# A change to a kernel

A Trainium2 kernel in raw Bass. Each change is traced through the code before it is run; then its result is given, and at the end why.

## The inputs

From the reference program:

~~~python
D_MODEL = 1024
BATCH = 1
SEQ = 128
DEPTH = 2
DEC_BATCH = 1
DEC_SEQ = 512
PAST_LEN = 128
GRID_W = 64
H_A = 6
DA = 32
V_A = 2 * DA
W_B = 256
CONV_W = 3
H_C = 6
NOPE_C = 64
ROPE_C = 32
QK_C = NOPE_C + ROPE_C
V_C = 64
Q_RANK = 192
KV_RANK = 128
IN_COLS = 2 * H_A * 2 * DA + H_A * V_A + 3 * W_B + Q_RANK + KV_RANK + ROPE_C
MIX_W = H_A * V_A + W_B + H_C * V_C
D_FF = 2816
N_EXPERTS = 8
TOP_K = 2
MOE_FF = 1024
N_DENSE = (DEPTH + 1) // 2
N_MOE = DEPTH // 2
ROPE_THETA = 10000.0
Q_BLOCK = 128
EPS = 1e-6
F32 = jnp.float32
kernel_name = 'hybrid_diffattn_shortconv_mla_denoise_step'
~~~

The reference program's inputs, by name, type and shape:

~~~text
x_prompt: float32 [1, 128, 1024]
x_sample: float32 [1, 512, 1024]
cache_diff_k: float32 [1, 2, 128, 6, 2, 32]
cache_diff_v: float32 [1, 2, 128, 6, 64]
cache_mla_ckv: float32 [1, 2, 128, 128]
cache_mla_krope: float32 [1, 2, 128, 32]
c: float32 [1, 1024]
c_ctx: float32 [1024]
w_ada: float32 [2, 1024, 6144]
b_ada: float32 [2, 6144]
norm_mix: float32 [2, 1024]
norm_ffn: float32 [2, 1024]
w_in: float32 [2, 1024, 2272]
qnorm_a: float32 [2, 32]
knorm_a: float32 [2, 32]
lambda_q1: float32 [2, 32]
lambda_k1: float32 [2, 32]
lambda_q2: float32 [2, 32]
lambda_k2: float32 [2, 32]
subln_a: float32 [2, 64]
conv_w: float32 [2, 3, 256]
conv_b: float32 [2, 256]
norm_qa: float32 [2, 192]
w_qb: float32 [2, 192, 576]
norm_kva: float32 [2, 128]
w_kb: float32 [2, 128, 384]
w_vb: float32 [2, 128, 384]
qnorm_c: float32 [2, 96]
knorm_c: float32 [2, 96]
w_out: float32 [2, 1024, 1024]
ffn_w_gate: float32 [1, 1024, 2816]
ffn_w_up: float32 [1, 1024, 2816]
ffn_w_down: float32 [1, 2816, 1024]
router_w: float32 [1, 1024, 8]
moe_w_gate: float32 [1, 8, 1024, 1024]
moe_w_up: float32 [1, 8, 1024, 1024]
moe_w_down: float32 [1, 8, 1024, 1024]
~~~

## The kernel

This version passes the check below. Parts that the changes do not touch are left out, as marked.

~~~python
import math
from contextlib import ExitStack
import numpy as np
import concourse.bass as bass
from concourse import mybir
P = 128
D_MODEL, KC = 1024, 8
CTX, LAT = 128, 512
TOK = CTX + LAT
NT = TOK // P
HALF = TOK // 2
DEPTH = 2
HEADS = 6
DA, VA_W = 32, 64
NOPE, ROPE_W = 64, 32
QK = NOPE + ROPE_W
Q_RANK, KV_RANK = 192, 128
QR = Q_RANK // 2
A_W = HEADS * 2 * DA
W_B = 256
C_W = Q_RANK + KV_RANK + ROPE_W
IN_COLS = 3 * A_W + 3 * W_B + C_W
B_COL = 3 * A_W
C_COL = B_COL + 3 * W_B
D_FF, EXPERTS, MOE_FF = 2816, 8, 1024
GRID_W = 64
EPS = 1e-6
KEYS = 5 * P
KT_TILES = 6
RAW_SLOTS = 4
UNIT = 2048
ADA_COLS = UNIT // KC
ADA_UNITS = 6 * D_MODEL // ADA_COLS
N_ADA = DEPTH * ADA_UNITS
U_CONV, U_QKV, U_LATENT, U_OUT, U_FFN = 0, 3, 11, 12, 16
# ... lines 36 to 39 left out
FFN_UNITS = [DENSE_ROUNDS * ROUND + 2 * TAIL_PAIRS + 4, EXPERTS * ROUND]
LAYER_U = [0, U_FFN + FFN_UNITS[0]]
SMALL_W = HEADS * QK * 2 + 2 * A_W
R_MIX, R_FFN, R_BADA, R_CW, R_CB, R_QA, N_ROWS = 0, 8, 16, 64, 70, 72, 74
# ... lines 44 to 49 stand in the diff
    for v in range(u):
        r = v - LAYER_U[1] if v >= LAYER_U[1] else v
# ... lines 52 to 57 stand in the diff
    def then(self, instruction):
        self.n += 1
        instruction.then_inc(self.sem, 1)
        self.engine.wait_ge(self.sem, self.n + self.offset)
    def begin(self, offset):
        self.start, self.offset = self.n, offset
        return self.n
    def end(self, start, per, trips):
        assert self.n - start == per, (self.n - start, per)
        self.n, self.offset = start + per * trips, 0
def trunk_program(nc, I, O):
    f32, f32r = mybir.dt.float32, mybir.dt.float32r
    ALU, ACT, AX = mybir.AluOpType, mybir.ActivationFunctionType, mybir.AxisListType
    nc_base = (nc.sbuf_base + 31) // 32 * 32
    ctx = ExitStack()
    with ctx:
        def at(name, shape, offset, dt=f32):
            return nc.alloc_sbuf_tensor_at(name, shape, dt, offset=nc_base + offset)
        OFF_X, OFF_RAW, OFF_SPLIT, OFF_H = 0, 20480, 53248, 86016
        OFF_R = OFF_H + 40960
        OFF_QC, OFF_E, OFF_OB = OFF_R + 35328, OFF_R + 46848, OFF_R + 62208
        OFF_U = OFF_R + 67328
        OFF_CN = OFF_U + 3200
        OFF_S = OFF_R + 77568
        xT = at("xT", [P, KC, TOK], OFF_X)
        raw = [at(f"raw{i}", [P, UNIT], OFF_RAW + i * UNIT * 4) for i in range(RAW_SLOTS)]
# ... lines 84 to 90 stand in the diff
        CKT = [at(f"CKT{i}", [P, 2, P], OFF_CT + 3072 * i + 2048, f32r) for i in range(2)]
# ... lines 92 to 106 stand in the diff
        sqn = at("sqn", [P, HEADS * QK], OFF_U)
        CC = at("CC", [P, KV_RANK + ROPE_W], OFF_U + 2560)
# ... lines 109 to 119 stand in the diff
        AT = at("AT", [P, 2, TOK], OFF_R + 66560)
        RW = at("RW", [P, KC * EXPERTS], OFF_R + 71680)
        RWS = at("RWS", [P, 2, KC * EXPERTS], OFF_R + 71936, f32r)
# ... lines 123 to 133 left out
        def small(name, width, dt=f32):
            t = at(name, [P, width], s_off[0], dt)
            s_off[0] += -(-width * 4 // 32) * 32
            return t
        ident, ones = small("ident", P), small("ones", P)
        MOD = small("MOD", DEPTH * 48 * 2)[:, :].rearrange("p (l m v) -> p l m v", l=DEPTH, v=2)
        GS = small("GS", DEPTH * 2 * KC * 2)[:, :].rearrange("p (l n k v) -> p l n k v", l=DEPTH, n=2, v=2)
        VEC = small("VEC", DEPTH * N_ROWS)[:, :].rearrange("p (l r) -> p l r", l=DEPTH)
        ROPE = small("ROPE", 4 * 64)[:, :].rearrange("p (t s d) -> p t s d", t=4, s=2)
        GR = small("GR", DEPTH * G_W)[:, :].rearrange("p (l g) -> p l g", l=DEPTH)
        CSIL = small("CSIL", 2 * KC)[:, :].rearrange("p (v k) -> p k v", v=2)
        LAM, LTMP = small("LAM", DEPTH), small("LTMP", DEPTH * 2)
# ... lines 146 to 164 stand in the diff
        S = {n: ctx.enter_context(nc.semaphore(n)) for n in names}
        raw_ready = [ctx.enter_context(nc.semaphore(f"raw_ready{i}")) for i in range(RAW_SLOTS)]
        set_free = [S["setA_free"], S["setB_free"]]
        block = ctx.enter_context(nc.Block())
# ... lines 169 to 273 left out
        def _(pool):
# ... lines 275 to 313 left out
                nc.gpsimd.tensor_tensor(tail, tail, scratch, ALU.add).then_inc(S["roped"], 1)
            pool.wait_ge(S["setup_done"], 1)
            pool.wait_ge(S["iota_ready"], 8)
            stores = 0
            for l in range(DEPTH):
                for m in range(2 * NT):
                    g, t = m // NT, m % NT
                    buf = QA if g == 0 else KA
                    pool.wait_ge(S["normed"], l * 21 + m + 1)
                    gain_rope(l, buf[:, t, :].rearrange("p (g d) -> p g d", d=DA), t, 2 * HEADS, DA,
                              (G_QA, G_KA)[g], rope_a[:, :].rearrange("p (g d) -> p g d", d=DA), t > 0)
                    if g == 1 and t == 0:
                        pool.wait_ge(S["roped"], l * 21 + NT + 1)
# ... lines 327 to 345 stand in the diff
                stores += 32
                tiles = [(i % 2, i // 2) for i in range(2 * NT)] + [(1, NT)]
                for i, (k, t) in enumerate(tiles):
# ... lines 349 to 354 stand in the diff
                    gain = GR[:, l, G_SUB:G_SUB + VA_W].unsqueeze(1).broadcast_to([P, HEADS, VA_W])
                    nc.gpsimd.tensor_tensor(v, v, gain, ALU.mult).then_inc(S["subln_gained"], 1)
            for t in range(NT):
                pool.wait_ge(S["y_storedA"], t + 1)
                pool.wait_ge(S["y_storedB"], t + 1)
                dst = O["y_prompt"][0] if t == 0 else O["y_sample"][0, (t - 1) * P:t * P]
                pool.dma_start(dst, xn[:, t, :]).then_inc(S["stores"], 16)
                stores += 16
            pool.wait_ge(S["stores"], stores)
# ... lines 364 to 370 left out
        def mixer_act(A, act, l, base, split_hi, squares, nsq, root):
            act.wait_ge(S["unit_used"], base + 1)
            A.copy(UU[:, :, :].rearrange("p c (h n) -> p (c h) n", h=2), PS[:, 0:4, 0:HALF]).then_inc(S["setA_free"], 1)
# ... lines 374 to 376 left out
            act.wait_ge(set_free[0], products_before(base, 0) + 2)
            if l:
# ... lines 379 to 385 stand in the diff
            for g in range(4):
                split_hi(base + U_QKV + 2 * g + 2)
                for t in range(NT):
                    m = g * NT + t
                    if t < NT - 1:
# ... lines 391 to 397 stand in the diff
                        squares(dst, A_W).then_inc(S["nsq_ready"], 1)
                        nsq[0] += 1
# ... lines 400 to 405 left out
            act.wait_ge(S["proj_free"], l * 20 + 20)
            for t in range(NT):
                ssq = SSC[:, 2 * (t % 2):2 * (t % 2) + 2]
                squares(CN[:, t, 0:Q_RANK], Q_RANK, accum=ssq[:, 0:1]).then_inc(S["act"], 1)
                act.wait_ge(S["act"], 3 * (l * NT + t) + 1)
                A.activation(sqn[:, 0:KV_RANK], CN[:, t, Q_RANK:Q_RANK + KV_RANK], ACT.Square,
                             accum_out=ssq[:, 1:2]).then_inc(S["act"], 1)
                act.wait_ge(S["act"], 3 * (l * NT + t) + 2)
                A.activation(ssq[:, 0:1], ssq[:, 0:1], ACT.Identity, bias=eps[:, :], scale=1.0 / Q_RANK)
                A.activation(ssq[:, 1:2], ssq[:, 1:2], ACT.Identity, bias=eps[:, :], scale=1.0 / KV_RANK).then_inc(
                    S["act"], 1)
                act.wait_ge(S["act"], 3 * (l * NT + t) + 3)
# ... lines 418 to 425 stand in the diff
                if t < NT:
                    for j in range(2):
                        A.activation(CQT[t % 2][:, 0, j, :], bank[0:QR, j * P:(j + 1) * P], ACT.Identity,
                                     scale=VEC[0:QR, l, R_QA + j:R_QA + j + 1])
                A.copy(CKT[t % 2][:, 0, :], bank[:, 2 * P:3 * P]).then_inc(S["ct_hi"], 1)
            turned_hi(0)
            for t in range(KT_TILES):
                if t + 1 < KT_TILES:
                    turned_hi(t + 1)
                act.wait_ge(S["lat_ready"], l * KT_TILES + t + 1)
                if t < NT:
                    A.copy(QC[:, t, :, :].rearrange("p h d -> p (h d)").rearrange("p (a n) -> p a n", a=2),
                           PS[:, 2:4, 0:288]).then_inc(S["lat_q"], 1)
# ... lines 439 to 445 stand in the diff
                    nsq[0] += 1
                act.wait_ge(S["lat_k"], l * KT_TILES + t + 1)
                squares(KCn[:, t, :, :], HEADS * QK, HEADS).then_inc(S["nsq_ready"], 1)
                nsq[0] += 1
# ... lines 450 to 509 stand in the diff
            for t in range(NT):
                squares(QA[:, t, :], A_W).then_inc(S["nsq_ready"], 1)
# ... lines 512 to 634 left out
        def mixer_dve(V, dve, ch, l, base, split_lo, sums, finish, refine, nsq):
# ... lines 636 to 657 left out
            def turned_lo(t):
                dve.wait_ge(S["ct_hi"], l * KT_TILES + t + 1)
                bank = PS[:, t % 2, :]
# ... lines 661 to 665 left out
                V.tensor_tensor(CKT[t % 2][:, 1, :], bank[:, 2 * P:3 * P], CKT[t % 2][:, 0, :].bitcast(f32),
                                ALU.subtract).then_inc(S["ct_lo"], 1)
            turned_lo(0)
# ... lines 669 to 677 stand in the diff
                sums(HEADS, QK, (S["normed"], n))
# ... lines 679 to 753 stand in the diff
            V.tensor_tensor(MIX[:, 1, 3:5, :], CONV[:, :, :], MIX[:, 0, 3:5, :].bitcast(f32), ALU.subtract).then_inc(
                S["conv_lo"], 1)
            for t in range(NT + 1):
                if t < NT:
                    sums(HEADS, VA_W, (S["subln_done"], l * NT + t - 1) if t > 1 else (S["normed"], (l + 1) * 21))
                if t:
                    finish(QA[:, t - 1, :].rearrange("p (h e) -> p h e", e=VA_W)).then_inc(S["subln_done"], 1)
# ... lines 761 to 831 left out
        def _(dve):
# ... lines 833 to 859 left out
            V.tensor_reduce(LTMP[:, :].rearrange("p (l i) -> p l i", l=DEPTH), LB[:, :, 0:4:2, :], op=ALU.add,
                            axis=AX.X).then_inc(S["lam_summed"], 1)
# ... lines 862 to 865 left out
            dve.wait_ge(S["lam_exp"], 1)
            for l in range(DEPTH):
                l_init = 0.8 - 0.6 * math.exp(-0.3 * l)
                ch.then(V.tensor_tensor(LAM[:, l:l + 1], LTMP[:, 2 * l + 1:2 * l + 2], LTMP[:, 2 * l:2 * l + 1],
                                        ALU.subtract))
# ... lines 871 to 880 stand in the diff
                    ins = V.tensor_tensor(GS[:, l, norm, :, :], GS[:, l, norm, :, :], g, ALU.mult)
                    if l == 1 and norm == 1:
                        ins.then_inc(S["mod_ready"], 1)
                    else:
                        ch.then(ins)
            dve.wait_ge(S["mod_ready"], 1)
# ... lines 887 to 903 left out
                V.tensor_scalar(s_, s_, 1.0 / d, EPS, ALU.mult, ALU.add).then_inc(S["nsq_used"], 1)
# ... lines 905 to 988 left out
        def mixer_pe(T, pe, l, base, turn, product):
# ... lines 990 to 1014 left out
            def turn_c(t):
# ... lines 1016 to 1025 left out
                turn(PS[:, t % 2, 2 * P:3 * P], kv).then_inc(S["ct_turned"], 1)
            pe.wait_ge(S["split_lo"], base + U_LATENT + 1)
            qw = HEADS * QK
            passes = ((0, 0), (1, 0), (0, 1))
            turn_c(0)
            for t in range(KT_TILES):
                if t + 1 < KT_TILES:
                    turn_c(t + 1)
# ... lines 1034 to 1040 stand in the diff
                            for a, w in passes:
                                T.matmul(PS[:, 2 + hf, 0:288], CQT[t % 2][:, a, j, :],
                                         WL[0:QR, w, j * qw + hf * 288:j * qw + (hf + 1) * 288],
                                         start=(j == 0 and a == 0 and w == 0), stop=(j == 1 and w == 1))
                for i in range(2):
                    for a, w in passes:
                        ins = T.matmul(PS[:, 4 + i, 0:A_W], CKT[t % 2][:, a, :],
                                       WL[:, w, 2 * qw + i * A_W:2 * qw + (i + 1) * A_W],
                                       start=(a == 0 and w == 0), stop=(w == 1))
# ... lines 1050 to 1132 stand in the diff
                if i == 0:
                    pe.wait_ge(S["subln_gained"], l * NT + t + 1)
                if w >= 2:
                    pe.wait_ge(S["mix_lo"], l * 10 + w - 1)
                for c in range(3):
                    src = QA[:, t, c * P:(c + 1) * P] if i == 0 else OC[:, t, c * P:(c + 1) * P]
# ... lines 1139 to 1183 left out
        def _(pe):
            T = nc.tensor
            def turn(out, in_):
                return T.transpose(out, in_, ident[0:in_.shape[0], 0:in_.shape[0]])
# ... lines 1188 to 1208 left out
            pe.wait_ge(S["small_loaded"], 16 * (2 + 6 * DEPTH))
            for l in range(DEPTH):
                turn(PS[:, 2, l * P:(l + 1) * P], VR[:, l, :])
# ... lines 1212 to 1229 stand in the diff
                    q = 2 * l + norm
                    for kc in range(KC):
# ... lines 1232 to 1269 left out
def kernel(**inputs):
# ... lines 1271 to 1273 left out
    arrays, I, O = {}, {}, {}
# ... lines 1275 to 1277 left out
        I[name] = nc.dram_tensor("in_" + name, a.shape, mybir.dt.from_np(a.dtype), kind="ExternalInput").ap()
    table = rope_table()
    arrays["in_rope"] = table
    I["rope"] = nc.dram_tensor("in_rope", table.shape, mybir.dt.float32, kind="ExternalInput").ap()
    for name, shape in _OUTPUTS:
        O[name] = nc.dram_tensor("out_" + name, shape, mybir.dt.float32, kind="ExternalOutput").ap()
# ... lines 1284 to 1286 left out
~~~

## The check

Each version is built for the chip and then run in the instruction-level simulator with its race detector on. The run must end, and the outputs must be finite and agree with the reference within bounds. A version can fail by a data race, a semaphore race, a deadlock, NaN or inf, wrong values, a read of memory that it has not written, or a refusal by the build. The simulator fills memory that was never written with NaN and refuses most reads of bytes that still belong to an earlier tile.

## Change 1, to the kernel above

~~~diff
--- before.py
+++ after.py
@@ -44,6 +44,10 @@
 G_QA, G_KA, G_SUB, G_KV, G_QC, G_KC, G_W = 0, 32, 64, 128, 256, 352, 448
 M_SHIFT1, M_SCALE1, M_GATE1, M_SHIFT2, M_SCALE2, M_GATE2 = 0, 8, 16, 24, 32, 40
 NORMS = 31
+ITEMS = 2 * HEADS * NT
+A_ITEMS = HEADS * NT
+SCORES = 3 * HEADS * NT
+TURNS = 9 * HEADS
 TILE_ORDER = [1, 2, 3, 4, 0]
 def products_before(u, parity=None):
     n = 0
@@ -52,6 +56,21 @@
         if (r < U_QKV or r >= U_OUT) and (parity is None or v % 2 == parity):
             n += 1
     return n
+def score_of(j, c):
+    return 2 * j + c if j < A_ITEMS else A_ITEMS + j
+def comps_of(j):
+    return 2 if j < A_ITEMS else 1
+def groups_of(h):
+    return 6 if h < HEADS else 3
+def groups_before(h):
+    return 6 * min(h, HEADS) + 3 * max(h - HEADS, 0)
+def groups_at(k, place):
+    if k < 0 or k % NT > 2 or k // NT + 1 >= 2 * HEADS:
+        return None
+    h = k // NT + 1
+    if groups_of(h) == 6:
+        return h, 2 * (k % NT) + place
+    return (h, k % NT) if place == 0 else None
 class Chain:
     def __init__(self, engine, sem):
         self.engine, self.sem, self.n, self.offset = engine, sem, 0, 0
@@ -84,7 +103,8 @@
         split = [at(f"split{i}", [P, 2, UNIT], OFF_SPLIT + i * UNIT * 8, f32r) for i in range(2)]
         H = at("H", [P, 2, KC, TOK], OFF_H, f32r)
         MIX = at("MIX", [P, 2, KC, TOK], OFF_H, f32r)
-        VC = at("VC", [P, KT_TILES, 2, A_W], OFF_H, f32r)
+        VC = at("VC", [P, KT_TILES, A_W], OFF_H)
+        PT = [at(f"PT{i}", [P, KEYS], OFF_H + 9216 + 2560 * i) for i in range(2)]
         KCn = at("KCn", [P, KT_TILES, HEADS, QK], OFF_H + 18432)
         OFF_CT = OFF_H + 32256
         CQT = [at(f"CQT{i}", [QR, 2, 2, P], OFF_CT + 3072 * i, f32r) for i in range(2)]
@@ -92,15 +112,12 @@
         rope_c = at("rope_c", [P, HEADS, ROPE_W], OFF_CT + 6144)
         QA = at("QA", [P, NT, A_W], OFF_R)
         KA = at("KA", [P, KT_TILES, A_W], OFF_R + 7680)
-        VA = at("VA", [P, KT_TILES, 2, A_W], OFF_R + 16896, f32r)
-        rope_a = at("rope_a", [P, A_W], OFF_R + 16896)
+        VA = at("VA", [P, KT_TILES, A_W], OFF_R + 16896)
+        rope_a = at("rope_a", [P, A_W], OFF_R + 26112)
         QC = at("QC", [P, NT, HEADS, QK], OFF_QC)
         OC = at("OC", [P, NT, HEADS * QK], OFF_QC)[:, :, 0:A_W]
-        VN = at("VN", [P, KT_TILES, A_W], OFF_QC)
         WL = at("WL", [P, 2, SMALL_W], OFF_E, f32r)
-        E = at("E", [P, 2, 2, KEYS], OFF_E)
-        PTH = at("PTH", [P, KEYS], OFF_E + 10240, f32r)
-        PTL = at("PTL", [P, KEYS], OFF_E + 12800, f32r)
+        E = at("E", [P, 3, 2, KEYS], OFF_E)
         CONV = at("CONV", [P, 2, TOK], OFF_OB)
         UU = at("UU", [P, 2, TOK], OFF_U)
         rstdT = at("rstdT", [P, TOK], OFF_U)
@@ -109,11 +126,10 @@
         HM = at("HM", [P, 2, TOK], OFF_U + 5120)
         CN = at("CN", [P, NT, C_W], OFF_CN)
         KS = at("KS", [P, KT_TILES, 2, 4, DA], OFF_U)
-        CS = at("CS", [P, NT + KT_TILES, QK], OFF_U)
         QT = [at(f"QT{s}", [P, 2, TOK], OFF_SPLIT + s * 16384, f32r) for s in range(2)]
         KT = [at(f"KT{s}", [P, 2, KT_TILES * P], OFF_SPLIT + s * 16384 + 5120, f32r) for s in range(2)]
         QS = [at(f"QS{s}", [P, NT, 2, 4, DA], OFF_SPLIT + s * 16384 + 11264) for s in range(2)]
-        LT = [at(f"LT{s}", [QK, 2, (NT + KT_TILES) * P], OFF_SPLIT + s * 16384, f32r) for s in range(2)]
+        LT = [at(f"LT{s}", [QK, (NT + KT_TILES) * P], OFF_SPLIT + s * 16384) for s in range(2)]
         ACTB = at("ACTB", [P, 2, KC, TOK], OFF_R, f32r)
         COMB = at("COMB", [P, EXPERTS, TOK], OFF_R + 40960)
         SG = at("SG", [P, 2, TOK], OFF_R + 61440)
@@ -146,19 +162,18 @@
         SS, SSC = small("SS", 24), small("SSC", 4)
         RT, RTC = small("RT", 24), small("RTC", 4)
         NT_ = small("NT_", 24)
-        NM, SM, RC, CNEG = small("NM", 4), small("SM", 4), small("RC", 4), small("CNEG", 2)
+        NM, SM, RC, CNEG = small("NM", 6), small("SM", 6), small("RC", 6), small("CNEG", 3)
         iota8, eps = small("iota8", 8), small("eps", 1)
         assert nc_base + s_off[0] <= nc.sbuf_usable_end, (nc_base + s_off[0], nc.sbuf_usable_end)
         PS = ctx.enter_context(nc.psum_tensor("PS", [P, 8, 512], f32))
         PSF = PS[:, :, :].rearrange("p b n -> p (b n)")
         names = ("const_ready small_loaded x_loaded x_turned x_stored vec_turned vec_stored silu_c "
-                 "ada_used mod_ready lam_in lam_summed lam_exp setup_done "
+                 "ada_used ada_out mod_ready lam_in lam_summed lam_exp setup_done "
                  "split_hi split_lo unit_used sq_ready sq_used hm_ready h_hi h_lo "
                  "setA_free setB_free proj_ready proj_free "
-                 "nsq_ready nsq_used root_ready x_root eps_ready normed roped v_split cache_loaded stores "
-                 "ct_turned ct_hi ct_lo lat_ready lat_q lat_k v_lo subln_gained "
-                 "stack_hi stack_lo turned turnA turnB scored max_ready exp_ready w_ready pt_ready "
-                 "pt_hi pt_lo o_ready o_stored lstack_q lstack_k lturned lt_hi lt_lo "
+                 "nsq_ready nsq_used root_ready x_root eps_ready normed roped cache_loaded stores "
+                 "ct_turned ct_hi ct_lo lat_ready lat_q lat_k subln_gained "
+                 "stacked turned turn_out scored max_ready exp_ready w_ready pt_ready pt_out o_ready o_stored "
                  "subln_done mix_turned mix_hi mix_lo conv_hi conv_lo act_ready act_hi act_lo "
                  "router_loaded router_hi router_lo logits_ready top_ready top_exp comb_ready comb_turned comb_stored "
                  "y_turned y_storedA y_storedB dve act pool iota_ready").split()
@@ -327,19 +342,9 @@
                         pool.dma_start(O["new_diff_k"][0, l].rearrange("s h c d -> s (h c d)"),
                                        KA[:, 0, :]).then_inc(S["stores"], 16)
                         stores += 16
-                pool.wait_ge(S["roped"], l * 21 + 2 * NT)
-                pool.wait_ge(S["cache_loaded"], (l + 1) * 64)
-                for t in range(KT_TILES):
-                    if t < NT:
-                        pool.wait_ge(S["proj_free"], l * 20 + 2 * NT + t + 1)
-                    if t == 0:
-                        pool.dma_start(O["new_diff_v"][0, l].rearrange("s h e -> s (h e)"),
-                                       VN[:, 0, :]).then_inc(S["stores"], 16)
-                        stores += 16
-                    ch.then(nc.gpsimd.tensor_copy(VA[:, t, 0, :], VN[:, t, :]))
-                    nc.gpsimd.tensor_tensor(VA[:, t, 1, :], VN[:, t, :], VA[:, t, 0, :].bitcast(f32),
-                                            ALU.subtract).then_inc(S["v_split"], 1)
-                pool.wait_ge(S["stores"], stores)
+                pool.wait_ge(S["proj_free"], l * 20 + 2 * NT + 1)
+                pool.dma_start(O["new_diff_v"][0, l].rearrange("s h e -> s (h e)"), VA[:, 0, :]).then_inc(S["stores"], 16)
+                stores += 16
                 pool.wait_ge(S["nsq_used"], l * NORMS + 2 * NT + 1)
                 pool.dma_start(O["new_mla_ckv"][0, l], CN[:, 0, Q_RANK:Q_RANK + KV_RANK]).then_inc(S["stores"], 16)
                 pool.dma_start(O["new_mla_krope"][0, l], CN[:, 0, Q_RANK + KV_RANK:C_W]).then_inc(S["stores"], 16)
@@ -349,6 +354,22 @@
                     pool.wait_ge(S["normed"], l * 21 + 2 * NT + i + 1)
                     gain_rope(l, KCn[:, t, :, :] if k else QC[:, t, :, :], t, HEADS, QK, G_KC if k else G_QC,
                               rope_c[:, :, :], 0 < t < 5)
+                pool.wait_ge(S["roped"], (l + 1) * 21)
+                pool.wait_ge(S["cache_loaded"], (l + 1) * 64)
+                pool.wait_ge(S["unit_used"], LAYER_U[l] + U_LATENT + 1)
+                pool.wait_ge(S["lat_k"], (l + 1) * KT_TILES)
+                pool.wait_ge(S["stores"], stores)
+                for h in range(HEADS):
+                    if h:
+                        pool.wait_ge(S["turned"], l * TURNS + 6 * h)
+                    for buf, stack, hi, lo in ((QA, QS[h % 2], (0, 2), (1, 3)), (KA, KS, (0, 1), (2, 3))):
+                        src = buf[:, :, h * 2 * DA:(h + 1) * 2 * DA].rearrange("p t (c d) -> p t c d", c=2)
+                        nc.gpsimd.tensor_copy(stack[:, :, :, hi[1], :].bitcast(f32r), src)
+                        ch.then(nc.gpsimd.tensor_copy(stack[:, :, :, hi[0], :].bitcast(f32r), src))
+                        for row in lo:
+                            ins = nc.gpsimd.tensor_tensor(stack[:, :, :, row, :].bitcast(f32r), src, stack[:, :, :, 0, :],
+                                                          ALU.subtract)
+                    ins.then_inc(S["stacked"], 1)
                 for t in range(NT):
                     pool.wait_ge(S["subln_done"], l * NT + t + 1)
                     v = QA[:, t, :].rearrange("p (h e) -> p h e", e=VA_W)
@@ -379,7 +400,7 @@
                 act.wait_ge(S["stores"], l * 64)
             act.dma_start(KA[:, 5, :], I["cache_diff_k"][0, l].rearrange("s h c d -> s (h c d)")).then_inc(
                 S["cache_loaded"], 16)
-            act.dma_start(VN[:, 5, :], I["cache_diff_v"][0, l].rearrange("s h e -> s (h e)")).then_inc(
+            act.dma_start(VA[:, 5, :], I["cache_diff_v"][0, l].rearrange("s h e -> s (h e)")).then_inc(
                 S["cache_loaded"], 16)
             act.dma_start(CC[:, 0:KV_RANK], I["cache_mla_ckv"][0, l]).then_inc(S["cache_loaded"], 16)
             act.dma_start(CC[:, KV_RANK:], I["cache_mla_krope"][0, l]).then_inc(S["cache_loaded"], 16)
@@ -391,7 +412,7 @@
                         act.wait_ge(S["proj_ready"], l * 16 + g * (NT - 1) + t + 1)
                     else:
                         act.wait_ge(S["unit_used"], base + U_QKV + 2 * g + 2)
-                    dst, w = ((QA[:, t, :], A_W), (KA[:, t, :], A_W), (VN[:, t, :], A_W), (CN[:, t, :], C_W))[g]
+                    dst, w = ((QA[:, t, :], A_W), (KA[:, t, :], A_W), (VA[:, t, :], A_W), (CN[:, t, :], C_W))[g]
                     A.copy(dst, PS[:, m % 8, 0:w]).then_inc(S["proj_free"], 1)
                     if g < 2:
                         act.wait_ge(S["proj_free"], l * 20 + m + 1)
@@ -418,8 +439,6 @@
                 A.activation(RTC[:, 2 * (t % 2):2 * (t % 2) + 2], ssq, ACT.Sqrt).then_inc(S["nsq_ready"], 1)
                 nsq[0] += 1
             act.wait_ge(S["unit_used"], base + U_LATENT)
-            act.wait_ge(S["stores"], l * 64 + 32)
-            act.wait_ge(S["v_split"], 6 * (l + 1))
             def turned_hi(t):
                 act.wait_ge(S["ct_turned"], l * KT_TILES + t + 1)
                 bank = PS[:, t % 2, :]
@@ -439,7 +458,7 @@
                 rope = CN[:, t, Q_RANK + KV_RANK:C_W] if t < NT else CC[:, KV_RANK:]
                 A.copy(KCn[:, t, :, NOPE:QK], rope.unsqueeze(1).broadcast_to([P, HEADS, ROPE_W]))
                 A.copy(KCn[:, t, :, 0:NOPE], PS[:, 4, 0:A_W].rearrange("p (h d) -> p h d", h=HEADS))
-                A.copy(VC[:, t, 0, :], PS[:, 5, 0:A_W]).then_inc(S["lat_k"], 1)
+                A.copy(VC[:, t, :], PS[:, 5, 0:A_W]).then_inc(S["lat_k"], 1)
                 if t < NT:
                     act.wait_ge(S["lat_q"], l * NT + t + 1)
                     squares(QC[:, t, :, :], HEADS * QK, HEADS).then_inc(S["nsq_ready"], 1)
@@ -450,60 +469,41 @@
                 if t < NT:
                     root(HEADS, QK)
                 root(HEADS, QK)
-            act.wait_ge(S["roped"], (l + 1) * 21)
-            act.wait_ge(S["cache_loaded"], (l + 1) * 64)
-            act.wait_ge(S["stores"], (l + 1) * 64)
-            def head_items(comps, head, item0, score0):
-                def exps(ti):
-                    par = (head + ti) % 2
-                    cols = KEYS if TILE_ORDER[ti] else P
-                    for c in range(comps):
-                        slot = c if comps == 2 else par
-                        act.wait_ge(S["max_ready"], score0 + comps * ti + c + 1)
-                        out = E[:, par, c, 0:cols]
+            def turn_out(h, g):
+                act.wait_ge(S["turned"], l * TURNS + groups_before(h) + g + 1)
+                s = h % 2
+                if h < HEADS:
+                    dst = (QT[s] if g < 3 else KT[s])[:, :, :].rearrange("p c n -> p (c n)")
+                    first, end = 512 * (g % 3), (2 * TOK if g < 3 else 12 * P)
+                else:
+                    dst, first, end = LT[s], 512 * g, 11 * P
+                n = min(512, end - first)
+                A.copy(dst[:, first:first + n], PS[0:dst.shape[0], 1, 0:n]).then_inc(S["turn_out"], 1)
+            for g in range(6):
+                turn_out(0, g)
+            for k in range(-2, ITEMS):
+                if k + 2 < ITEMS:
+                    j = k + 2
+                    cols = KEYS if TILE_ORDER[j % NT] else P
+                    for c in range(comps_of(j)):
+                        n = score_of(j, c)
+                        bank, m = 2 + 2 * (n % 2), 2 * (j % 3) + c
+                        act.wait_ge(S["max_ready"], l * SCORES + n + 1)
+                        out = E[:, j % 3, c, 0:cols]
                         if cols == KEYS:
-                            src, out = PS[:, 2 + 2 * slot:4 + 2 * slot, 0:HALF], out.rearrange("p (a n) -> p a n", a=2)
+                            src, out = PS[:, bank:bank + 2, 0:HALF], out.rearrange("p (a n) -> p a n", a=2)
                         else:
-                            src = PS[:, 2 + 2 * slot, 0:P]
-                        A.activation(out, src, ACT.Exp, bias=NM[:, 2 * par + c:2 * par + c + 1],
-                                     accum_out=SM[:, 2 * par + c:2 * par + c + 1]).then_inc(S["exp_ready"], 1)
-                exps(0)
-                for ti in range(NT):
-                    if ti + 1 < NT:
-                        exps(ti + 1)
-                    cols = KEYS if TILE_ORDER[ti] else P
-                    act.wait_ge(S["pt_ready"], item0 + ti + 1)
-                    if ti:
-                        act.wait_ge(S["o_ready"], item0 + ti)
-                    A.copy(PTH[:, 0:cols], PSF[:, 3072:3072 + cols]).then_inc(S["pt_hi"], 1)
-            with act.Fori(0, HEADS // 2) as i:
-                for s in range(2):
-                    h = i * 2 + s
-                    item0 = h * NT + l * 60
-                    for buf, stack, rows in ((QA, QS[s], (0, 2)), (KA, KS, (0, 1))):
-                        src = buf[:, :, bass.ds(h * 2 * DA, 2 * DA)].rearrange("p t (c d) -> p t c d", c=2)
-                        for row in rows:
-                            ins = A.copy(stack[:, :, :, row, :].bitcast(f32r), src)
-                    ins.then_inc(S["stack_hi"], 1)
-                    for g in (0, 2, 4):
-                        act.wait_ge(S["turned"], h * 6 + l * 36 + g + 1)
-                        dst = (QT[s] if g < 3 else KT[s])[:, :, :].rearrange("p c n -> p (c n)")
-                        first = 512 * (g % 3)
-                        n = min(512, (2 * TOK if g < 3 else 12 * P) - first)
-                        A.copy(dst[:, first:first + n], PS[:, 0, 0:n]).then_inc(S["turnA"], 1)
-                    head_items(2, s, item0, h * 10 + l * 90)
-            with act.Fori(0, HEADS // 2) as i:
-                for s in range(2):
-                    h = i * 2 + s
-                    item0 = h * NT + l * 60 + 30
-                    act.wait_ge(S["o_ready"], item0)
-                    A.copy(CS[:, 0:NT, :], QC[:, :, bass.ds(h, 1), :].rearrange("p t a d -> p t (a d)")).then_inc(
-                        S["lstack_q"], 1)
-                    for g in range(3):
-                        act.wait_ge(S["lturned"], h * 3 + l * 18 + g + 1)
-                        n = min(512, 11 * P - 512 * g)
-                        A.copy(LT[s][:, 0, 512 * g:512 * g + n], PS[0:QK, g % 2, 0:n]).then_inc(S["lt_hi"], 1)
-                    head_items(1, s, item0, h * NT + l * 90 + 60)
+                            src = PS[:, bank, 0:P]
+                        A.activation(out, src, ACT.Exp, bias=NM[:, m:m + 1], accum_out=SM[:, m:m + 1]).then_inc(
+                            S["exp_ready"], 1)
+                if (hg := groups_at(k, 0)) is not None:
+                    turn_out(*hg)
+                if k >= 0:
+                    cols = KEYS if TILE_ORDER[k % NT] else P
+                    act.wait_ge(S["pt_ready"], l * ITEMS + k + 1)
+                    A.copy(PT[k % 2][:, 0:cols], PSF[:, 3072:3072 + cols]).then_inc(S["pt_out"], 1)
+                if (hg := groups_at(k, 1)) is not None:
+                    turn_out(*hg)
             act.wait_ge(S["o_stored"], (l + 1) * 60)
             split_hi(base + U_OUT)
             A.copy(MIX[:, 0, 3:5, :], CONV[:, :, :]).then_inc(S["conv_hi"], 1)
@@ -669,9 +669,6 @@
             for t in range(KT_TILES):
                 if t + 1 < KT_TILES:
                     turned_lo(t + 1)
-                dve.wait_ge(S["lat_k"], l * KT_TILES + t + 1)
-                V.tensor_tensor(VC[:, t, 1, :], PS[:, 5, 0:A_W], VC[:, t, 0, :].bitcast(f32), ALU.subtract).then_inc(
-                    S["v_lo"], 1)
                 n = l * 21 + 2 * NT + 2 * t
                 if t < NT:
                     sums(HEADS, QK, (S["normed"], n))
@@ -679,75 +676,40 @@
                 if t < NT:
                     finish(QC[:, t, :, :]).then_inc(S["normed"], 1)
                 finish(KCn[:, t, :, :]).then_inc(S["normed"], 1)
-            def head_items(comps, head, item0, score0, store):
-                def maxima(ti):
-                    par = (head + ti) % 2
-                    for c in range(comps):
-                        slot = c if comps == 2 else par
-                        dve.wait_ge(S["scored"], score0 + comps * ti + c + 1)
-                        if TILE_ORDER[ti]:
-                            src, ax = PS[:, 2 + 2 * slot:4 + 2 * slot, 0:HALF], AX.XY
+            for k in range(-2, ITEMS + 1):
+                if k + 2 < ITEMS:
+                    j = k + 2
+                    for c in range(comps_of(j)):
+                        n = score_of(j, c)
+                        bank, m = 2 + 2 * (n % 2), 2 * (j % 3) + c
+                        dve.wait_ge(S["scored"], l * SCORES + n + 1)
+                        if TILE_ORDER[j % NT]:
+                            src, ax = PS[:, bank:bank + 2, 0:HALF], AX.XY
                         else:
-                            src, ax = PS[:, 2 + 2 * slot, 0:P], AX.X
-                        V.tensor_reduce(NM[:, 2 * par + c:2 * par + c + 1], src, op=ALU.max, axis=ax,
-                                        negate=True).then_inc(S["max_ready"], 1)
-                maxima(0)
-                for ti in range(NT):
-                    if ti + 1 < NT:
-                        maxima(ti + 1)
-                    par = (head + ti) % 2
-                    cols = KEYS if TILE_ORDER[ti] else P
-                    dve.wait_ge(S["exp_ready"], score0 + comps * (ti + 1))
-                    ch.then(V.reciprocal(RC[:, 2 * par:2 * par + comps], SM[:, 2 * par:2 * par + comps]))
-                    if comps == 2:
-                        ch.then(V.tensor_scalar(CNEG[:, par:par + 1], RC[:, 2 * par + 1:2 * par + 2],
-                                                SM[:, 2 * par:2 * par + 1], LAM[:, l:l + 1], ALU.mult, ALU.mult))
-                        V.scalar_tensor_tensor(out=E[:, par, 0, 0:cols], in0=E[:, par, 1, 0:cols],
-                                               scalar=CNEG[:, par:par + 1], in1=E[:, par, 0, 0:cols],
+                            src, ax = PS[:, bank, 0:P], AX.X
+                        V.tensor_reduce(NM[:, m:m + 1], src, op=ALU.max, axis=ax, negate=True).then_inc(
+                            S["max_ready"], 1)
+                if 0 <= k + 1 < ITEMS:
+                    j = k + 1
+                    m, cols = 2 * (j % 3), KEYS if TILE_ORDER[j % NT] else P
+                    dve.wait_ge(S["exp_ready"], l * SCORES + score_of(j, comps_of(j) - 1) + 1)
+                    if j >= 3:
+                        dve.wait_ge(S["o_stored"], l * ITEMS + j - 2)
+                    n = comps_of(j)
+                    ch.then(V.reciprocal(RC[:, m:m + n], SM[:, m:m + n]))
+                    if n == 2:
+                        ch.then(V.tensor_scalar(CNEG[:, j % 3:j % 3 + 1], RC[:, m + 1:m + 2], SM[:, m:m + 1],
+                                                LAM[:, l:l + 1], ALU.mult, ALU.mult))
+                        V.scalar_tensor_tensor(out=E[:, j % 3, 0, 0:cols], in0=E[:, j % 3, 1, 0:cols],
+                                               scalar=CNEG[:, j % 3:j % 3 + 1], in1=E[:, j % 3, 0, 0:cols],
                                                op0=ALU.mult, op1=ALU.add).then_inc(S["w_ready"], 1)
-                    dve.wait_ge(S["pt_hi"], item0 + ti + 1)
-                    V.tensor_tensor(PTL[:, 0:cols], PSF[:, 3072:3072 + cols], PTH[:, 0:cols].bitcast(f32),
-                                    ALU.subtract).then_inc(S["pt_lo"], 1)
-                    dve.wait_ge(S["o_ready"], item0 + ti + 1)
-                    V.tensor_scalar(store(TILE_ORDER[ti]), PS[:, par, 0:VA_W],
-                                    RC[:, 2 * par:2 * par + 1], None, ALU.mult).then_inc(S["o_stored"], 1)
-            dve.wait_ge(S["roped"], (l + 1) * 21)
-            dve.wait_ge(S["cache_loaded"], (l + 1) * 64)
-            with dve.Fori(0, HEADS // 2) as i:
-                start = ch.begin(i * 20)
-                for s in range(2):
-                    h = i * 2 + s
-                    dve.wait_ge(S["stack_hi"], h + l * HEADS + 1)
-                    for buf, stack, rows in ((QA, QS[s], (1, 3)), (KA, KS, (2, 3))):
-                        src = buf[:, :, bass.ds(h * 2 * DA, 2 * DA)].rearrange("p t (c d) -> p t c d", c=2)
-                        for row in rows:
-                            ins = V.tensor_tensor(stack[:, :, :, row, :].bitcast(f32r), src, stack[:, :, :, 0, :],
-                                                  ALU.subtract)
-                    ins.then_inc(S["stack_lo"], 1)
-                    for g in (1, 3, 5):
-                        dve.wait_ge(S["turned"], h * 6 + l * 36 + g + 1)
-                        dst = (QT[s] if g < 3 else KT[s])[:, :, :].rearrange("p c n -> p (c n)")
-                        first = 512 * (g % 3)
-                        V.tensor_copy(dst[:, first:first + 512], PS[:, 1, :]).then_inc(S["turnB"], 1)
-                    head_items(2, s, h * NT + l * 60, h * 10 + l * 90,
-                               lambda t, h=h: QA[:, t, bass.ds(h * VA_W, VA_W)])
-                ch.end(start, 20, HEADS // 2)
-            with dve.Fori(0, HEADS // 2) as i:
-                start = ch.begin(i * 10)
-                for s in range(2):
-                    h = i * 2 + s
-                    dve.wait_ge(S["o_ready"], h * NT + l * 60 + 30)
-                    V.tensor_copy(CS[:, NT:, :], KCn[:, :, bass.ds(h, 1), :].rearrange("p t a d -> p t (a d)")).then_inc(
-                        S["lstack_k"], 1)
-                    for g in range(3):
-                        dve.wait_ge(S["lt_hi"], h * 3 + l * 18 + g + 1)
-                        n = min(512, 11 * P - 512 * g)
-                        V.tensor_tensor(LT[s][:, 1, 512 * g:512 * g + n], PS[0:QK, g % 2, 0:n],
-                                        LT[s][:, 0, 512 * g:512 * g + n].bitcast(f32), ALU.subtract).then_inc(
-                            S["lt_lo"], 1)
-                    head_items(1, s, h * NT + l * 60 + 30, h * NT + l * 90 + 60,
-                               lambda t, h=h: OC[:, t, bass.ds(h * VA_W, VA_W)])
-                ch.end(start, 10, HEADS // 2)
+                if k >= 1:
+                    j = k - 1
+                    h, t, m = j // NT, TILE_ORDER[j % NT], 2 * (j % 3)
+                    dst = (QA[:, t, h * VA_W:(h + 1) * VA_W] if h < HEADS else
+                           OC[:, t, (h - HEADS) * VA_W:(h - HEADS + 1) * VA_W])
+                    dve.wait_ge(S["o_ready"], l * ITEMS + j + 1)
+                    V.tensor_scalar(dst, PS[:, 0, 0:VA_W], RC[:, m:m + 1], None, ALU.mult).then_inc(S["o_stored"], 1)
             dve.wait_ge(S["o_stored"], (l + 1) * 60)
             split_lo(base + U_OUT)
             dve.wait_ge(S["conv_hi"], l + 1)
@@ -871,10 +833,14 @@
                 ins = V.tensor_scalar(LAM[:, l:l + 1], LAM[:, l:l + 1], float(-l_init), None, ALU.add)
             ins.then_inc(S["setup_done"], 1)
             for l in range(DEPTH):
-                dve.wait_ge(S["ada_used"], (l + 1) * ADA_UNITS)
-                bias = VEC[:, l, R_BADA:R_BADA + 48].unsqueeze(2).broadcast_to([P, 48, 2])
-                ch.then(V.tensor_tensor(MOD[:, l, :, :], PS[:, 3 + l, 0:96].rearrange("p (m v) -> p m v", v=2),
-                                        bias, ALU.add))
+                with dve.Fori(0, ADA_UNITS // RAW_SLOTS) as i:
+                    for s in range(RAW_SLOTS):
+                        dve.wait_ge(S["ada_used"], l * ADA_UNITS + s + 1 + i * RAW_SLOTS)
+                        m = 2 * (i * RAW_SLOTS + s)
+                        bias = VEC[:, l, bass.ds(R_BADA + m, 2)].unsqueeze(2).broadcast_to([P, 2, 2])
+                        V.tensor_tensor(MOD[:, l, bass.ds(m, 2), :], PS[:, 4 + s, 0:4].rearrange("p (m v) -> p m v", v=2),
+                                        bias, ALU.add).then_inc(S["ada_out"], 1)
+                dve.wait_ge(S["ada_out"], (l + 1) * ADA_UNITS)
                 for norm, m in ((0, M_SCALE1), (1, M_SCALE2)):
                     ch.then(V.tensor_scalar(GS[:, l, norm, :, :], MOD[:, l, m:m + KC, :], 1.0, None, ALU.add))
                     g = VEC[:, l, (R_MIX, R_FFN)[norm]:(R_MIX, R_FFN)[norm] + KC].unsqueeze(2).broadcast_to([P, KC, 2])
@@ -1034,7 +1000,6 @@
                 pe.wait_ge(S["ct_lo"], l * KT_TILES + t + 1)
                 if t:
                     pe.wait_ge(S["lat_k"], l * KT_TILES + t)
-                    pe.wait_ge(S["v_lo"], l * KT_TILES + t)
                 if t < NT:
                     for hf in range(2):
                         for j in range(2):
@@ -1050,83 +1015,71 @@
                 ins.then_inc(S["lat_ready"], 1)
             pe.wait_ge(S["lat_ready"], (l + 1) * KT_TILES)
             pe.sem_inc(S["unit_used"], 1)
-            def head_items(comps, head, item0, score0, scores, V, v_at):
-                def score(ti):
-                    par = (head + ti) % 2
-                    t = TILE_ORDER[ti]
-                    for c in range(comps):
-                        slot = c if comps == 2 else par
-                        if comps * ti + c >= 2:
-                            pe.wait_ge(S["exp_ready"], score0 + comps * ti + c - 1)
-                        for hf in range(2 if t else 1):
-                            ins = scores(c, t, hf, PS[:, 2 + 2 * slot + hf, 0:HALF if t else P])
-                        ins.then_inc(S["scored"], 1)
-                score(0)
-                for ti in range(NT):
-                    if ti + 1 < NT:
-                        score(ti + 1)
-                    par, t = (head + ti) % 2, TILE_ORDER[ti]
-                    if comps == 2:
-                        pe.wait_ge(S["w_ready"], item0 - l * 30 + ti + 1)
+            def turn_group(h, g):
+                n = l * TURNS + groups_before(h) + g
+                if h or g:
+                    pe.wait_ge(S["turn_out"], n)
+                if h < HEADS:
+                    stack, tiles, first = (QS[h % 2], NT, 4 * g) if g < 3 else (KS, KT_TILES, 4 * (g - 3))
+                    blocks = [stack[:, j % tiles, j // tiles, :, :].rearrange("p a d -> p (a d)")
+                              for j in range(first, min(first + 4, 2 * tiles))]
+                else:
+                    blocks = [QC[:, j, h - HEADS, :] if j < NT else KCn[:, j - NT, h - HEADS, :]
+                              for j in range(4 * g, min(4 * g + 4, NT + KT_TILES))]
+                for i, block in enumerate(blocks):
+                    ins = turn(PS[0:block.shape[1], 1, i * P:(i + 1) * P], block)
+                ins.then_inc(S["turned"], 1)
+            def score(j, c):
+                h, t, n = j // NT, TILE_ORDER[j % NT], score_of(j, c)
+                s = h % 2
+                if n >= 2:
+                    pe.wait_ge(S["exp_ready"], l * SCORES + n - 1)
+                if j % NT == 0 and c == 0:
+                    pe.wait_ge(S["turn_out"], l * TURNS + groups_before(h + 1))
+                width = HALF if t else P
+                for hf in range(2 if t else 1):
+                    first = P + hf * HALF if t else 0
+                    if h < HEADS:
+                        q, k_ = QT[s][:, c, t * P:(t + 1) * P], KT[s][:, c, first:first + width]
                     else:
-                        pe.wait_ge(S["exp_ready"], score0 + ti + 1)
-                    n = 5 if t else 1
-                    for j in range(n):
-                        ins = turn(PSF[:, 3072 + j * P:3072 + (j + 1) * P], E[:, par, 0, j * P:(j + 1) * P])
+                        q, k_ = LT[s][:, t * P:(t + 1) * P], LT[s][:, TOK + first:TOK + first + width]
+                    ins = T.matmul(PS[:, 2 + 2 * (n % 2) + hf, 0:width], q, k_, start=True, stop=True)
+                ins.then_inc(S["scored"], 1)
+            pe.wait_ge(S["lat_k"], (l + 1) * KT_TILES)
+            pe.wait_ge(S["roped"], (l + 1) * 21)
+            pe.wait_ge(S["stacked"], l * HEADS + 1)
+            for g in range(6):
+                turn_group(0, g)
+            for k in range(-2, ITEMS + 1):
+                if k + 2 < ITEMS:
+                    for c in range(comps_of(k + 2)):
+                        score(k + 2, c)
+                if (hg := groups_at(k, 0)) is not None:
+                    if hg[0] < HEADS and hg[1] == 0:
+                        pe.wait_ge(S["stacked"], l * HEADS + hg[0] + 1)
+                    turn_group(*hg)
+                if k >= 1:
+                    j = k - 1
+                    h, t = j // NT, TILE_ORDER[j % NT]
+                    pe.wait_ge(S["pt_out"], l * ITEMS + j + 1)
+                    if j:
+                        pe.wait_ge(S["o_stored"], l * ITEMS + j)
+                    tiles = range(1, 6) if t else range(1)
+                    V, col = (VA, h * VA_W) if h < HEADS else (VC, (h - HEADS) * VA_W)
+                    for i, kt in enumerate(tiles):
+                        ins = T.matmul(PS[:, 0, 0:VA_W], PT[j % 2][:, i * P:(i + 1) * P], V[:, kt, col:col + VA_W],
+                                       start=(i == 0), stop=(i == len(tiles) - 1))
+                    ins.then_inc(S["o_ready"], 1)
+                if 0 <= k < ITEMS:
+                    if comps_of(k) == 2:
+                        pe.wait_ge(S["w_ready"], l * A_ITEMS + k + 1)
+                    else:
+                        pe.wait_ge(S["exp_ready"], l * SCORES + score_of(k, 0) + 1)
+                    for i in range(5 if TILE_ORDER[k % NT] else 1):
+                        ins = turn(PSF[:, 3072 + i * P:3072 + (i + 1) * P], E[:, k % 3, 0, i * P:(i + 1) * P])
                     ins.then_inc(S["pt_ready"], 1)
-                    pe.wait_ge(S["pt_lo"], item0 + ti + 1)
-                    if ti >= 2:
-                        pe.wait_ge(S["o_stored"], item0 + ti - 1)
-                    for j in range(n):
-                        tile_ = 1 + j if t else 0
-                        for pt, s_ in ((PTH, 0), (PTH, 1), (PTL, 0)):
-                            ins = T.matmul(PS[:, par, 0:VA_W], pt[:, j * P:(j + 1) * P],
-                                           V[:, tile_, s_, v_at], start=(j == 0 and s_ == 0 and pt is PTH),
-                                           stop=(j == n - 1 and pt is PTL))
-                    ins.then_inc(S["o_ready"], 1)
-                pe.wait_ge(S["o_stored"], item0 + NT)
-            pe.wait_ge(S["v_split"], (l + 1) * 6)
-            with pe.Fori(0, HEADS // 2) as i:
-                for s in range(2):
-                    h = i * 2 + s
-                    pe.wait_ge(S["stack_lo"], h + l * HEADS + 1)
-                    for g in range(6):
-                        if g >= 2:
-                            pe.wait_ge(S[("turnA", "turnB")[g % 2]], h * 3 + l * 18 + g // 2)
-                        stack, tiles, first = (QS[s], NT, 4 * g) if g < 3 else (KS, KT_TILES, 4 * (g - 3))
-                        for j in range(first, min(first + 4, 2 * tiles)):
-                            ins = turn(PS[:, g % 2, (j - first) * P:(j - first + 1) * P],
-                                       stack[:, j % tiles, j // tiles, :, :].rearrange("p a d -> p (a d)"))
-                        ins.then_inc(S["turned"], 1)
-                    pe.wait_ge(S["turnA"], h * 3 + l * 18 + 3)
-                    pe.wait_ge(S["turnB"], h * 3 + l * 18 + 3)
-                    def scores(c, t, hf, out, s=s):
-                        first = P + hf * HALF if t else 0
-                        return T.matmul(out, QT[s][:, c, t * P:(t + 1) * P],
-                                        KT[s][:, c, first:first + (HALF if t else P)], start=True, stop=True)
-                    head_items(2, s, h * NT + l * 60, h * 10 + l * 90, scores, VA, bass.ds(h * VA_W, VA_W))
-            pe.wait_ge(S["v_lo"], (l + 1) * KT_TILES)
-            with pe.Fori(0, HEADS // 2) as i:
-                for s in range(2):
-                    h = i * 2 + s
-                    pe.wait_ge(S["lstack_q"], h + l * HEADS + 1)
-                    pe.wait_ge(S["lstack_k"], h + l * HEADS + 1)
-                    for g in range(3):
-                        if g == 2:
-                            pe.wait_ge(S["lt_lo"], h * 3 + l * 18 + 1)
-                        for j in range(4 * g, min(4 * g + 4, NT + KT_TILES)):
-                            ins = turn(PS[0:QK, g % 2, (j - 4 * g) * P:(j - 4 * g + 1) * P], CS[:, j, :])
-                        ins.then_inc(S["lturned"], 1)
-                    pe.wait_ge(S["lt_lo"], h * 3 + l * 18 + 3)
-                    def scores(c, t, hf, out, s=s):
-                        first = TOK + (P + hf * HALF if t else 0)
-                        n = HALF if t else P
-                        for a, b in passes:
-                            ins = T.matmul(out, LT[s][:, a, t * P:(t + 1) * P], LT[s][:, b, first:first + n],
-                                           start=(a == 0 and b == 0), stop=(b == 1))
-                        return ins
-                    head_items(1, s, h * NT + l * 60 + 30, h * NT + l * 90 + 60, scores, VC,
-                               bass.ds(h * VA_W, VA_W))
+                if (hg := groups_at(k, 1)) is not None:
+                    turn_group(*hg)
             pe.wait_ge(S["o_stored"], (l + 1) * 60)
             for w in range(2 * NT):
                 t, i = w // 2, w % 2
@@ -1212,18 +1165,20 @@
             turn(PS[:, 2, 2 * P:2 * P + 2 * KC], CR[:, :]).then_inc(S["vec_turned"], 1)
             pe.wait_ge(S["silu_c"], 1)
             per = ADA_COLS // P
-            for l in range(DEPTH):
-                with pe.Fori(0, ADA_UNITS // RAW_SLOTS) as i:
-                    for s in range(RAW_SLOTS):
-                        n = l * ADA_UNITS + s
-                        pe.wait_ge(raw_ready[s], 16 * (l * ADA_UNITS // RAW_SLOTS + 1) + i * 16)
-                        W = raw[s][:, :].rearrange("p (k n) -> p k n", k=KC)
-                        for c in range(per):
-                            for k in range(KC):
-                                ins = T.matmul(PS[:, 3 + l, bass.ds(2 * (s * per + c) + i * (2 * per * RAW_SLOTS), 2)],
-                                               W[:, k, c * P:(c + 1) * P], CSIL[:, k, :], start=(k == 0),
-                                               stop=(k == KC - 1))
-                        ins.then_inc(S["ada_used"], 1)
+            def modulation(i, first):
+                for s in range(RAW_SLOTS):
+                    pe.wait_ge(raw_ready[s], 16 + i * 16)
+                    if not first:
+                        pe.wait_ge(S["ada_out"], s + 1 - RAW_SLOTS + i * RAW_SLOTS)
+                    W = raw[s][:, :].rearrange("p (k n) -> p k n", k=KC)
+                    for c in range(per):
+                        for k in range(KC):
+                            ins = T.matmul(PS[:, 4 + s, 2 * c:2 * c + 2], W[:, k, c * P:(c + 1) * P], CSIL[:, k, :],
+                                           start=(k == 0), stop=(k == KC - 1))
+                    ins.then_inc(S["ada_used"], 1)
+            modulation(0, True)
+            with pe.Fori(1, N_ADA // RAW_SLOTS) as i:
+                modulation(i, False)
             for l in range(DEPTH):
                 base = LAYER_U[l]
                 for norm in range(2):
~~~

### Trace

1. Hunks in order.
- Helpers: `score_of`, `groups_at`, ITEMS=60, A_ITEMS=30, SCORES=90, TURNS=54.
- Buffers: VC, VA and LT lose the hi/lo axis; PT0/PT1 are new; rope_a moves; VN, CS, PTH and PTL go; E gets three slots; NM/SM/RC are 6 wide and CNEG 3.
- Semaphores: `ada_out`, `stacked`, `turn_out`, `pt_out` added; `v_split`, `stack_*`, `v_lo`, `lt_*`, `pt_hi/lo` and others removed.
- Pool: v store straight from VA; six stack builds into QS and KS.
- ACT: v cache DMA and projection into VA; VC single; two waits dropped before `turned_hi`; pipelined exp, turn_out and PT copy.
- DVE: v_lo gone; pipelined max, combine and store; the ada evacuation becomes a loop over banks 4..7.
- PE: pipelined score, turn group, PV and E-transpose; ada matmuls go to bank 4+s.

2. Bytes.
- VA: 6*384*4 = 9216, so 16896..26112; rope_a 26112..27648, below OFF_QC at 35328. QC takes 11520 and ends at 46848 = OFF_E.
- E: 3*2*640*4 = 15360, ending exactly at OFF_OB, 62208. In OFF_H, VC ends at 9216, PT spans 9216..14336, KCn starts at 18432.
- LT is 11*128*4 = 5632, inside a split slot and below QS at 11264.
- The small tiles go from 16 to 24 bytes, still padded to 32.

All fits.

3. Does KS, at OFF_U..+6144, overwrite live CN, CC or sqn? Pool waits `roped (l+1)*21`, which follows all 21 `normed` (so the squares in sqn have been summed), `lat_k (l+1)*6` (ACT has read CN and CC), `unit_used LAYER_U+12` (PE done) and `stores` (64 per layer: k, v, ckv, krope). The store DMAs read CN; the wait is on the full total, so the DMA page's warning about partial counts does not bite. QS overlies split, and `unit_used` covers that too.

4. Pool stack order. `ch.then(... hi[0] ...)` waits for row 0 before the lo rows read it. The hi[1] rows, both lo rows of QS and the first lo row of KS carry no increment; the Trainium skill's GPSIMD page says each core takes instructions in order and completion needs all eight cores, so the last `stacked` covers them. KS is single: head h waits `turned` 6h, which is head h-1's six groups. The operands are SBUF only, legal for Pool. QA head columns are overwritten by the DVE store only after o_ready, which follows `turned` and so `stacked`.

5. Turn groups, bank 1. Group n waits `turn_out >= n`: for h=0, g=1 that is 1, for h=6, g=0 it is 36 (+54l). Head h is built at k=5(h-1)..+2; k=25..27 give head 6 groups 0..2, and k=55 gives h=12, None. The first score of head h is at k=5h-2, after the last group, and waits `groups_before(h+1)`. QT[s] was last read by head h-2, whose `max_ready` ACT has already waited for. LT[0] over KT[0]'s first 512 bytes falls under the same order.

6. Score banks 2..5. n=58 uses bank 2, n=59 bank 4, n=60 (item 30) bank 2; the wait for n=60 is exp_ready 59, so score 58 has been read. Exp follows `max_ready`, so DVE and ACT do not meet in a bank. For n=0,1 the latent banks 2..5 are freed by `lat_k` and roped.

7. E slots. Exp(j) at ACT step k=j-2 overwrites item j-3=k-1. ACT's step k-1 waited pt_ready k, after those transposes and after the in-place combine. In the B items the transposes do not wait for DVE, so can SM be overwritten before reciprocal(j-3)? Exp(j) waits max_ready(j), issued at DVE step j-2, and reciprocal(j-3) finished under `ch.then` at step j-4. NM is protected by the exp_ready wait at that step.

8. RC and CNEG. Reciprocal(j) at step j-1 waits o_stored j-2, meaning store of item j-3 done; DVE did it at step j-2. No cycle there. At j<3 in layer 1 the earlier o_stored 60 holds.

9. PT and banks 0, 6, 7. PE writes bank 6/7 for item k after PV(k-1) waited pt_out k, so item k-1 was copied. PT[k%2] was read by PV(k-2), ahead of pt_ready(k). PV(j) waits o_stored j, so bank 0 is drained. At k=60 PV(59) waits pt_out 60, and DVE's last store follows.

10. Deadlock check on a middle step, k=10. PE score(12) waits exp(11), ACT step 9, which needs max(11), DVE step 9, which needs score(11), PE step 9. PE's E(10) transposes wait w_ready 11 from DVE step 9, which needs exp(10) from ACT step 8. DVE step 9's store(8) needs PV(8), PE step 9. Every edge points to an earlier step or an earlier part of the same one.

11. Values. QT rows hi,lo,hi,lo against KT hi,hi,lo,lo give all four products. PV and B scores have both operands fp32. OC head hh writes columns 64hh..64hh+63 over QC heads at or below hh, already turned. RC, CNEG and LAM indices agree between producer and reader.

12. Removed waits. `stores l*64+32` and `v_split` guarded VN under QC; VN is gone. VA[:,5] sits in the same old ACTB area as KA[:,5], whose DMA has the same guard. Pool's cache_loaded wait precedes `stacked`, so PE's VA[5] read is ordered. The v store waits proj_free 11, item m=10. PE's dropped `v_lo` has lost its reader of bank 5.

13. Ada. N_ADA=48, 12 trips. Unit u=4i+s waits ada_out u-3: i=1, s=0 gives 1; i=11, s=3 gives 44. DVE writes MOD 2u, 2u+1 from four columns; c=0's group has closed before c=1 clears the bits. raw_ready 16+16i matches the old 16*(6l+1)+16i. Do banks 4..7 meet earlier x transposes, or the first norm's sums while DVE still reads? Those bank choices are in left-out lines (1188-1208, 1232-1269), so this stays open. Products need `mod_ready`, which follows ada_out 48. Whether a left-out line still names a dropped semaphore also cannot be seen.

14. Weighing. No printed line yields a fault. The riskiest new accesses are Pool's KS over CN, closed by `pool.wait_ge(S["stores"], stores)` with lat_k and roped, and the ada banks 4..7, closed in steady state by the ada_out wait and only unseen at the edges. If something fails, a PSUM race at those edges is likeliest. The forecast is a pass.

Verdict before the run: it passes the check (chance of passing: 79 in 100).

### Result

The version passed the check.

## Why change 1 passed

A near version failed with a data race:

~~~text
PsumBankConflict: PSUM bank conflict (core 0): PE WRITE(PS) and the earlier DVE READ(PS) both use PSUM bank 4, partitions 0-31, and nothing orders them: the earlier instruction is DVE instruction #25 and engine PE is only synchronized with DVE instructions through #12.
Prior Instruction I-3127 : DVE TensorTensor out=[dt.float32@MOD_109_set:R[DVE_tmp_3140][[192, 128], [1, 4]]] in=[dt.float32@PS_set+2048:[[4096, 128], [1, 4]], dt.float32@VEC_111_set:R[DVE_tmp_3134][[148, 128], [1, 2], [0, 2]]] op=AluOpType.add  update:S[ada_out]++1
[cut]
~~~

From that version to this one:

~~~diff
--- before.py
+++ after.py
@@ -1166,16 +1166,18 @@
             pe.wait_ge(S["silu_c"], 1)
             per = ADA_COLS // P
-            for l in range(DEPTH):
-                with pe.Fori(0, ADA_UNITS // RAW_SLOTS) as i:
-                    for s in range(RAW_SLOTS):
-                        pe.wait_ge(raw_ready[s], 16 * (l * ADA_UNITS // RAW_SLOTS + 1) + i * 16)
-                        if l:
-                            pe.wait_ge(S["ada_out"], l * ADA_UNITS + s - RAW_SLOTS + 1 + i * RAW_SLOTS)
-                        W = raw[s][:, :].rearrange("p (k n) -> p k n", k=KC)
-                        for c in range(per):
-                            for k in range(KC):
-                                ins = T.matmul(PS[:, 4 + s, 2 * c:2 * c + 2], W[:, k, c * P:(c + 1) * P], CSIL[:, k, :],
-                                               start=(k == 0), stop=(k == KC - 1))
-                        ins.then_inc(S["ada_used"], 1)
+            def modulation(i, first):
+                for s in range(RAW_SLOTS):
+                    pe.wait_ge(raw_ready[s], 16 + i * 16)
+                    if not first:
+                        pe.wait_ge(S["ada_out"], s + 1 - RAW_SLOTS + i * RAW_SLOTS)
+                    W = raw[s][:, :].rearrange("p (k n) -> p k n", k=KC)
+                    for c in range(per):
+                        for k in range(KC):
+                            ins = T.matmul(PS[:, 4 + s, 2 * c:2 * c + 2], W[:, k, c * P:(c + 1) * P], CSIL[:, k, :],
+                                           start=(k == 0), stop=(k == KC - 1))
+                    ins.then_inc(S["ada_used"], 1)
+            modulation(0, True)
+            with pe.Fori(1, N_ADA // RAW_SLOTS) as i:
+                modulation(i, False)
             for l in range(DEPTH):
                 base = LAYER_U[l]
~~~

The modulation matmuls now reuse four PSUM banks, one per raw slot (`PS[:, 4 + s, ...]`), on every trip, while DVE reads each bank into `MOD`. `raw_ready` orders PE only after the weight load, not after DVE's read. The line that keeps the reuse right is `pe.wait_ge(S["ada_out"], s + 1 - RAW_SLOTS + i * RAW_SLOTS)`, on every trip but the first. Unit u = 4i + s waits for u - 3 evacuations, so unit u - 4, the bank's last user, has been read.

The near version put the wait under `if l:`. Its layer 1 counts were the same, but units 4 to 23 of layer 0 wrote banks with no wait for DVE. The message shows that: a PE write against a DVE read of bank 4 whose update is `S[ada_out]`, with `PS_set+2048`, which is 4 × 512. The trip is not printed; likely it is a layer 0 reuse at `s` = 0.

The rule comes from the message and the Trainium skill's PSUM page: two engines must not use one bank and quadrant at once unless something orders them. The earlier kernel needed no such wait, because its matmuls wrote bank `3 + l` at fresh columns and DVE read it only after `ada_used` reached the layer's 24 units.

On a chip. No chip run of this version is shown, and a pass in the simulator leaves that open.

The trace in hindsight. The forecast was right. Step 13 decided it: its counts hold on recounting (1 at i=1, s=0; 44 at i=11, s=3; 12 trips), and they state the ordering that the near version lacked in layer 0. Step 14 ranked KS over CN beside it.

One slip: step 2 says "The small tiles go from 16 to 24 bytes"; that is true of `NM`, `SM` and `RC`, but `CNEG` goes from 8 to 12. All still pad to 32.

Step 13 left two doubts on left-out lines: the use of banks 4..7 before and after the modulation loop, and leftover names of dropped semaphores. The pass settles both for the checker.

To carry over. When a PSUM result moves from fresh columns to a few banks reused per trip, check that the writer waits for the evacuation of that bank's previous use on every trip after the first, including within the first layer, not only from the second layer on.
